# A change to a kernel

A Trainium2 kernel in Tile for eight cores. Each change is traced through the code before it is run; then its result is given, and at the end why.

## The inputs

From the reference program:

~~~python
D_MODEL = 1024
BATCH = 1
SEQ = 1024
DEPTH = 2
GRID_W = 64
CTX_LEN = 256
N_MIXERS = 2
MIXER_MLA = 0
MIXER_CONV = 1
N_HEADS = 8
QK_NOPE = 128
QK_ROPE = 64
V_HEAD = 128
Q_LORA = 256
KV_LORA = 128
CONV_W = 3
D_FF = ((8 * D_MODEL + 3 * 256 - 1) // (3 * 256)) * 256
ROPE_THETA = 10000.0
NORM_EPS = 1e-6
Q_BLOCK = 128
ATTN_SCALE = 1.0 / math.sqrt(QK_NOPE + QK_ROPE)
N_MLA_LAYERS = (DEPTH + N_MIXERS - 1) // N_MIXERS
N_CONV_LAYERS = DEPTH // N_MIXERS
kernel_name = "hybrid_mla_shortconv_dit_block"
_drawn_inputs = setup_float32
def setup_float32(seed: int = 0) -> dict:
    key = jax.random.key(0)
    ks = jax.random.split(key, 24)
    f32 = jnp.float32
    def nrm(k, shape, scale):
        return jax.random.normal(k, shape, f32) * scale
    def gain(k, shape):
        return 1.0 + 0.02 * jax.random.normal(k, shape, f32)
    d = D_MODEL
    return {
        "x": nrm(ks[0], (BATCH, SEQ, d), 1.0),
        "c": nrm(ks[1], (BATCH, d), 1.0),
        "ctx": nrm(ks[2], (BATCH, CTX_LEN, d), 1.0),
        "c_ctx": nrm(ks[3], (d,), 1.0),
        "ada_w": nrm(ks[4], (DEPTH, d, 6 * d), 0.5 * d ** -0.5),
        "ada_b": nrm(ks[5], (DEPTH, 6 * d), 0.02),
        "norm_mix": gain(ks[6], (DEPTH, d)),
        "norm_ffn": gain(ks[7], (DEPTH, d)),
        "mla_w_dq": nrm(ks[8], (N_MLA_LAYERS, d, Q_LORA), d ** -0.5),
        "mla_q_norm": gain(ks[9], (N_MLA_LAYERS, Q_LORA)),
        "mla_w_uq": nrm(ks[10], (N_MLA_LAYERS, Q_LORA, N_HEADS * (QK_NOPE + QK_ROPE)), Q_LORA ** -0.5),
        "mla_w_dkv": nrm(ks[11], (N_MLA_LAYERS, d, KV_LORA + QK_ROPE), d ** -0.5),
        "mla_kv_norm": gain(ks[12], (N_MLA_LAYERS, KV_LORA)),
        "mla_w_ukv": nrm(ks[13], (N_MLA_LAYERS, KV_LORA, N_HEADS * (QK_NOPE + V_HEAD)), KV_LORA ** -0.5),
        "mla_w_o": nrm(ks[14], (N_MLA_LAYERS, N_HEADS * V_HEAD, d), (N_HEADS * V_HEAD) ** -0.5),
        "conv_w_in": nrm(ks[15], (N_CONV_LAYERS, d, 3 * d), d ** -0.5),
        "conv_w": nrm(ks[16], (N_CONV_LAYERS, CONV_W, d), CONV_W ** -0.5),
        "conv_w_out": nrm(ks[17], (N_CONV_LAYERS, d, d), d ** -0.5),
        "ffn_w_gate": nrm(ks[18], (DEPTH, d, D_FF), d ** -0.5),
        "ffn_w_up": nrm(ks[19], (DEPTH, d, D_FF), d ** -0.5),
        "ffn_w_down": nrm(ks[20], (DEPTH, D_FF, d), D_FF ** -0.5),
        "final_norm": gain(ks[21], (d,)),
    }
def setup_float32(seed=0):
    import zlib
    import numpy as np
    out = dict(_drawn_inputs(seed))
    spreads = {}
    factors = {'ctx': 6.91,
     'norm_mix': 4.946,
     'norm_ffn': 6.331,
     'mla_q_norm': 8.0,
     'mla_kv_norm': 8.0,
     'final_norm': 2.752}
    for name, (base, spread) in spreads.items():
        noise = np.random.default_rng([zlib.crc32(name.encode()), seed]).standard_normal(out[name].shape)
        drawn = base * np.exp(spread * noise) if base else spread * noise
        out[name] = __import__('jax').numpy.asarray(drawn.astype(out[name].dtype))
    for name, factor in factors.items():
        out[name] = (out[name] * factor).astype(out[name].dtype)
    return out
def setup_inputs():
    return {k: jnp.asarray(v).astype(jnp.bfloat16) for k, v in setup_float32(0).items()}
~~~

## The kernel

This version passes the check below. Parts that the changes do not touch are left out, as marked.

~~~python
import math
import numpy as np
from concourse import bass, mybir
from concourse.masks import make_identity
from concourse.replica_groups import (
    PhysicalAddress,
    get_dma_mask_from_physical,
    logical_to_physical_core_id,
)
A8 = ("core_a", "core_b", "hbm")
DT = mybir.dt
F32, BF, HF = DT.float32, DT.bfloat16, DT.float16
ALU = mybir.AluOpType
AF = mybir.ActivationFunctionType
AX = mybir.AxisListType
PSUM = bass.MemoryType.PSUM
D, T, C, H, FF = 1024, 128, 32, 8, 2816
TC = T + C
NKEY = 8 * TC
SCALE = 1.0 / math.sqrt(192.0)
EPS = 1e-6
GROUPS = [list(range(8))]
def input_shard_spec():
    return {
        "x": (None, A8, None),
        "ctx": (None, A8, None),
        "c": (None, A8),
        "c_ctx": (A8,),
        "ada_w": (None, A8, None),
        "ffn_w_gate": (None, None, "hbm"),
        "ffn_w_up": (None, None, "hbm"),
        "ffn_w_down": (None, "hbm", None),
    }
def rope_tables():
    n = np.arange(1024)
    freqs = (10000.0 ** (-np.arange(16, dtype=np.float64) / 16)).astype(np.float32)
    row = (n // 64).astype(np.float32)[:, None] * freqs
    col = (n % 64).astype(np.float32)[:, None] * freqs
    cos = np.concatenate([np.cos(row), np.cos(row), np.cos(col), np.cos(col)], 1).T
    sin = np.concatenate([-np.sin(row), np.sin(row), -np.sin(col), np.sin(col)], 1).T
    out = np.zeros((8, 128, 448), np.float32)
    for r in range(8):
        cr, sr = cos[:, r * 128 : r * 128 + 128], sin[:, r * 128 : r * 128 + 128]
        kc = np.concatenate([cr, np.ones((64, 32))], 1)
        ks = np.concatenate([sr, np.zeros((64, 32))], 1)
        out[r, :, 0:160] = np.concatenate([kc, kc], 0)
        out[r, :, 160:320] = np.concatenate([ks, ks], 0)
        out[r, :, 320:448] = np.concatenate([cr, sr], 0)
    return out.astype(np.float32)
def kernel(tc, ins, outs):
    nc = tc.nc
    out = outs[0]
    tab_dram = nc.inline_tensor(rope_tables(), name="rope_tab")
    from contextlib import ExitStack
    SYNC = mybir.DependencyInfo(mybir.DependencyClass.Sync, mybir.DependencyReason.DATA)
    def after(dma, other):
        tc.add_manual_dep(dma.ins, other.ins.name, SYNC, reason="order of DMA queue")
    with ExitStack() as es:
        es.enter_context(tc.manual_schedule(engines=None))
        const = es.enter_context(tc.sbuf_pool(name="const", bufs=1))
        acts = es.enter_context(tc.sbuf_pool(name="acts", bufs=1))
        wk = es.enter_context(tc.sbuf_pool(name="wk", bufs=2))
        wk1 = es.enter_context(tc.sbuf_pool(name="wk1", bufs=1))
        ws = es.enter_context(tc.sbuf_pool(name="ws", bufs=9))
        es2 = es.enter_context(ExitStack())
        early = es2.enter_context(tc.sbuf_pool(name="early", bufs=1))
        cc2 = const.tile([128, 2], BF, name="cc2")
        aw0 = early.tile([128, 2048], BF, name="aw0")
        xrow = early.tile([128, 1024], BF, name="xrow")
        crow = early.tile([32, 1024], BF, name="crow")
        prmA = early.tile([96, 128], BF, name="prmA")
        prmB = early.tile([67, 128], BF, name="prmB")
        wdkv = early.tile([128, 8, 192], BF, name="wdkv")
        tab = early.tile([128, 448], F32, name="tab")
        wdq = early.tile([128, 8, 256], BF, name="wdq")
        wuq = early.tile([128, 2, 1536], BF, name="wuq")
        wukv = early.tile([128, 2048], BF, name="wukv")
        nc.sync.dma_start(out=cc2[:, 0:1], in_=ins["c"][0, :].rearrange("(p o) -> p o", o=1))
        nc.scalar.dma_start(out=aw0[:], in_=ins["ada_w"][0, :, 0:2048])
        nc.sync.dma_start(out=cc2[:, 1:2], in_=ins["c_ctx"][:].rearrange("(p o) -> p o", o=1))
        nc.scalar.dma_start(out=prmA[:], in_=ins["ada_b"].rearrange("l (n p) -> (l n) p", p=128))
        nc.sync.dma_start(out=xrow[:], in_=ins["x"][0, :, :])
        nc.scalar.dma_start(out=prmB[0:16, :], in_=ins["norm_mix"].rearrange("l (n p) -> (l n) p", p=128))
        nc.sync.dma_start(out=crow[:], in_=ins["ctx"][0, :, :])
        nc.scalar.preload_act_table_set("natural_log_exp_and_others")
        nc.sync.dma_start(out=wdkv[:], in_=ins["mla_w_dkv"][0].rearrange("(k p) n -> p k n", p=128))
        pid_sp = nc.sync.partition_id()
        ev0 = early.tile([128, 9, 32], F32, name="ev0")
        ev1 = acts.tile([128, 8, 32], F32, name="ev1")
        kvall = acts.tile([128, 2, 8, TC], HF, name="kvall")
        es3 = es.enter_context(ExitStack())
        cc = es3.enter_context(
            tc.collective(replica_groups=GROUPS, shared_outs=[ev0[:, 0:8, :], kvall[:], ev1[:]], sems=3)
        )
        idn = const.tile([128, 128], BF, name="idn")
        make_identity(nc, idn[:])
        ones = const.tile([128, 128], BF, name="ones")
        nc.vector.memset(ones[:], 1.0)
        zeros = const.tile([128, 512], BF, name="zeros")
        nc.gpsimd.memset(zeros[:], 0.0)
        eps = const.tile([128, 1], F32, name="eps")
        nc.vector.memset(eps[:], EPS)
        idh = const.tile([128, 128], HF, name="idh")
        nc.vector.tensor_copy(out=idh[:], in_=idn[:])
        ssx = early.tile([128, 4], F32, name="ssx")
        nc.vector.memset(ssx[:], 1.0)
        colA = const.tile([128, 96], F32, name="colA")
        colB = const.tile([128, 67], F32, name="colB")
        mod0 = const.tile([128, 16, 2], F32, name="mod0")
        mod1 = const.tile([128, 80], F32, name="mod1")
        nmix = [colB[:, 0:8], colB[:, 8:16]]
        nffn = [colB[:, 16:24], colB[:, 24:32]]
        fnw, qnw, kvw, cvw = colB[:, 32:40], colB[:, 40:42], colB[:, 42:43], colB[:, 43:67]
        cvd = const.tile([128, 24, 128], BF, name="cvd")
        loads = []
        def chunk(src, nk, ncol):
            t = ws.tile([128, 4096], BF, name="wst", tag="wst")
            v = t[:, 0 : nk * ncol].rearrange("p (k n) -> p k n", k=nk)
            d = nc.sync.dma_start(out=v, in_=src)
            if len(loads) >= 3:
                after(d, loads[-3])
            loads.append(d)
            return v
        def rstd_of(ss_ps, n, width):
            lnv = wk.tile([128, 160], F32, name="lnv", tag="lnv")
            nc.scalar.activation(lnv[:, 0:width], ss_ps, AF.Ln, bias=eps[:], scale=1.0 / n)
            r = wk.tile([128, 160], F32, name="rstd", tag="rstd")
            nc.scalar.activation(r[:, 0:width], lnv[:, 0:width], AF.Exp, scale=-0.5)
            return r[:, 0:width]
        GRP = ((0, 4), (4, 6), (6, 8))
        sq = wk1.tile([128, 8, T], BF, name="sq")
        xa = wk1.tile([128, 8, T], F32, name="xa")
# ... lines 133 to 145 left out
        NORM_ORDER = (0, 1, 4, 5, 6, 2, 3, 7)
        def normed(dst, Bcol, gap=None):
# ... lines 148 to 155 left out
            xr = wk1.tile([128, 8, T], F32, name="xr", tag="xr")
            def mul(k):
                nc.vector.tensor_tensor(
                    out=xr[:, k : k + 2, :], in0=xa[:, k : k + 2, :], in1=r.unsqueeze(1).to_broadcast([128, 2, T]), op=ALU.mult
                )
            def add(k):
                nc.vector.tensor_tensor(
                    out=dst[:, k : k + 2, :], in0=xr[:, k : k + 2, :],
                    in1=Bcol[:, k : k + 2].unsqueeze(2).to_broadcast([128, 2, T]), op=ALU.add,
                )
# ... lines 166 to 173 left out
        def opened(i):
            p_ = bank(i)
            nc.tensor.matmul(p_[:], lhsT=idn[:], rhs=zeros[:], start=True, stop=False, skip_group_check=True)
            return p_
        def first_tiles(ws_, ps_, src):
            for k in NORM_ORDER:
                for w_, p_ in zip(ws_, ps_):
                    for j in range(4):
                        nc.tensor.matmul(
                            p_[:, j * 128 : j * 128 + 128], lhsT=w_[:, k, j * 128 : j * 128 + 128], rhs=src[:, k, :],
                            start=False, stop=k == NORM_ORDER[7], skip_group_check=True,
                        )
        xc = acts.tile([128, 8, T], BF, name="xc")
        xA = acts.tile([128, 8, T], F32, name="xA")
        qabs = acts.tile([128, 8, T], HF, name="qabs")
        qr2 = acts.tile([128, 8, T], HF, name="qr2")
        ckvk = acts.tile([128, 10, 128], HF, name="ckvk")
        oT = acts.tile([128, 8, 128], HF, name="oT")
        qsc = const.tile([128, 2], F32, name="qsc")
        ps = es.enter_context(tc.tile_pool(name="ps", bufs=1, space=PSUM))
        def bank(i, dt=F32):
            return ps.tile(
                [128, 2048 // mybir.dt.size(dt)], dt, name=f"b{i}", tag=f"b{i}_{mybir.dt.size(dt)}", offset=i * 2048
            )
        if True:
            ce = early.tile([128, 2], F32, name="ce")
            nc.scalar.activation(ce[:], cc2[:], AF.Exp, scale=-1.0)
            nc.vector.tensor_scalar(out=ce[:], in0=ce[:], scalar1=1.0, scalar2=None, op0=ALU.add)
            cr = early.tile([128, 2], F32, name="cr")
            nc.vector.reciprocal(out=cr[:], in_=ce[:])
            cs = early.tile([128, 2], F32, name="cs")
            nc.vector.tensor_tensor(out=cs[:], in0=cc2[:], in1=cr[:], op=ALU.mult)
            c4 = const.tile([128, 2, 2], BF, name="c4")
            nc.vector.tensor_copy(out=c4[:, :, 0], in_=cs[:])
            nc.vector.tensor_tensor(out=c4[:, :, 1], in0=cs[:], in1=c4[:, :, 0], op=ALU.subtract)
            c4f = c4[:].rearrange("p a b -> p (a b)")
            pa = bank(7, F32)
            for n in range(16):
                nc.tensor.matmul(pa[:, n * 4 : n * 4 + 4], lhsT=aw0[:, n * 128 : n * 128 + 128], rhs=c4f, start=True, stop=True)
            sqj = early.tile([128, 512], BF, name="sqj")
            sqv = early.tile([128, 512], BF, name="sqv")
            def squares(row, n_, c_):
                nc.scalar.activation(sqj[0:n_, :], row[:, 0:512], AF.Square, accum_out=ssx[0:n_, c_ : c_ + 1])
                nc.vector.scalar_tensor_tensor(
                    out=sqv[0:n_, :], in0=row[:, 512:1024], scalar=1.0, in1=row[:, 512:1024], op0=ALU.mult, op1=ALU.mult,
                    accum_out=ssx[0:n_, c_ + 2 : c_ + 3],
                )
            squares(xrow, 128, 1)
            snd0 = early.tile([128, 32], F32, name="snd0")
            gate0 = nc.vector.tensor_reduce(
                out=snd0[:], in_=pa[:, 0:64].rearrange("p (n b) -> p n b", b=2), axis=AX.X, op=ALU.add
            )
            squares(crow, 32, 0)
            inc = cc.remote_dma_broadcast_einops(
                ev0[:, 0:8, :], snd0[:], remote_sem=cc.sems[0], repeat="R p f -> S p R f"
            )
            cc.wait_inc(cc.sems[0], inc, acquire=[ev0[:, 0:8, :]])
            d = nc.sync.dma_start(
                out=tab[:], in_=tab_dram[bass.ds(pid_sp, 1), :, :].rearrange("r p f -> p (r f)")
            )
            after(d, gate0)
            nc.sync.dma_start(out=wdq[:], in_=ins["mla_w_dq"][0].rearrange("(k p) n -> p k n", p=128))
            nc.sync.dma_start(out=wukv[:], in_=ins["mla_w_ukv"][0])
            nc.sync.dma_start(out=wuq[:], in_=ins["mla_w_uq"][0].rearrange("(k p) n -> p k n", p=128))
            nc.vector.tensor_tensor(out=ssx[:, 0:2], in0=ssx[:, 0:2], in1=ssx[:, 2:4], op=ALU.add)
            lnx = early.tile([128, 2], F32, name="lnx")
            nc.scalar.activation(lnx[:], ssx[:, 0:2], AF.Ln, bias=eps[:], scale=1.0 / D)
            rx = early.tile([128, 2], F32, name="rx")
            nc.scalar.activation(rx[:], lnx[:], AF.Exp, scale=-0.5)
            dg = early.tile([128, 2, 128], BF, name="dg")
            dgc = early.tile([32, 2, 32], BF, name="dgc")
            for t_, n_, r_ in ((dgc, 32, rx[0:32, 0:1]), (dg, 128, rx[:, 1:2])):
                i_ = idn[0:n_, 0:n_]
                nc.vector.tensor_scalar(out=t_[:, 0, :], in0=i_, scalar1=r_, scalar2=None, op0=ALU.mult)
                nc.vector.scalar_tensor_tensor(
                    out=t_[:, 1, :], in0=i_, scalar=r_, in1=t_[:, 0, :], op0=ALU.mult, op1=ALU.subtract
                )
            pt = bank(6, BF)
            nc.tensor.transpose(pt[:, 0:96], prmA[:], idn[0:96, 0:96])
            nc.tensor.transpose(pt[:, 128:144], prmB[0:16, :], idn[0:16, 0:16])
            nc.vector.tensor_copy(out=colA[:], in_=pt[:, 0:96])
            nc.vector.tensor_copy(out=colB[:, 0:16], in_=pt[:, 128:144])
            nc.vector.tensor_copy(
                out=ev0[:, 8, :].rearrange("p (n c) -> p n c", c=2), in_=colA[:, 0:16].unsqueeze(2).to_broadcast([128, 16, 2])
            )
            nc.vector.tensor_scalar(
                out=ev0[:, 8, 16:32], in0=ev0[:, 8, 16:32], scalar1=1.0, scalar2=None, op0=ALU.add
            )
            XRc = bank(2, F32)
            XRa = [bank(0, F32), bank(1, F32)]
            for k in range(8):
                for i in range(2):
                    nc.tensor.matmul(
                        XRc[:, k * 32 : k * 32 + 32], lhsT=crow[:, k * 128 : k * 128 + 128], rhs=dgc[:, i, :],
                        start=i == 0, stop=i == 1,
                    )
            for k in (4, 0, 5, 1, 6, 2, 7, 3):
                for i in range(2):
                    nc.tensor.matmul(
                        XRa[k // 4][:, (k % 4) * 128 : (k % 4) * 128 + 128], lhsT=xrow[:, k * 128 : k * 128 + 128],
                        rhs=dg[:, i, :], start=i == 0, stop=i == 1,
                    )
            px = bank(7, BF)
            for k in range(8):
                nc.tensor.transpose(px[:, k * 128 : k * 128 + 128], xrow[:, k * 128 : k * 128 + 128], idn[:])
            wkr = early.tile([128, 8, 2, 128], BF, name="wkr")
            for d_ in range(2):
                nc.scalar.copy(out=wkr[:, :, 0, d_ * 64 : d_ * 64 + 64], in_=wdkv[:, :, 128:192])
                src = wdkv[:, :, 128:192].rearrange("p k (g b e) -> p k g b e", g=2, b=2)
                dst = wkr[:, :, 1, d_ * 64 : d_ * 64 + 64].rearrange("p k (g b e) -> p k g b e", g=2, b=2)
                for b in range(2):
                    nc.vector.tensor_copy(out=dst[:, :, :, b, :], in_=src[:, :, :, 1 - b, :])
            nc.vector.tensor_reduce(
                out=mod0[:].rearrange("p n c -> p (n c)"), in_=ev0[:].rearrange("p r f -> p f r"), axis=AX.X, op=ALU.add
            )
            A0 = early.tile([128, 8, 2], F32, name="A0")
            nc.vector.tensor_tensor(
                out=A0[:], in0=mod0[:, 8:16, :], in1=nmix[0].unsqueeze(2).to_broadcast([128, 8, 2]), op=ALU.mult
            )
            h0 = early.tile([128, 8, TC], HF, name="h0")
            xcr = early.tile([128, 8, 32], F32, name="xcr")
            XRc = XRc[:, 0:256].rearrange("p (k t) -> p k t", k=8)
            nc.vector.tensor_tensor(
                out=xcr[:], in0=XRc, in1=A0[:, :, 1:2].to_broadcast([128, 8, 32]), op=ALU.mult
            )
            nc.vector.tensor_tensor(
                out=h0[:, :, T:TC], in0=xcr[:], in1=mod0[:, 0:8, 1:2].to_broadcast([128, 8, 32]), op=ALU.add
            )
            pk = [bank(3 + i, F32)[:, 0:160] for i in range(3)]
            KO = (4, 5, 0, 6, 1, 7, 2, 3)
            for k in KO:
                src = XRa[k // 4][:, (k % 4) * 128 : (k % 4) * 128 + 128]
                if k < 4:
                    nc.vector.tensor_scalar(
                        out=h0[:, k, 0:T], in0=src, scalar1=A0[:, k, 0:1], scalar2=mod0[:, k, 0:1],
                        op0=ALU.mult, op1=ALU.add,
                    )
                else:
                    nc.scalar.activation(h0[:, k, 0:T], src, AF.Identity, bias=mod0[:, k, 0:1], scale=A0[:, k, 0:1])
                nc.tensor.matmul(pk[0], lhsT=wdkv[:, k, 0:128], rhs=h0[:, k, :], start=k == KO[0], stop=k == KO[7])
            for j in range(2):
                for k in range(8):
                    nc.tensor.matmul(pk[1 + j], lhsT=wkr[:, k, j, :], rhs=h0[:, k, :], start=k == 0, stop=k == 7)
                if j == 0:
                    sqk = wk.tile([128, 160], BF, name="sqk", tag="sqk")
                    nc.scalar.activation(sqk[:], pk[0], AF.Square)
                    ssk = bank(6, F32)
                    nc.tensor.matmul(ssk[:, 0:TC], lhsT=ones[:], rhs=sqk[:], start=True, stop=True)
            for o_, n_, src in (
                (42, 1, ins["mla_kv_norm"][:, :]),
                (40, 2, ins["mla_q_norm"].rearrange("l (n p) -> (l n) p", p=128)),
                (16, 16, ins["norm_ffn"].rearrange("l (n p) -> (l n) p", p=128)),
                (43, 24, ins["conv_w"][0].rearrange("w (n p) -> (w n) p", p=128)),
                (32, 8, ins["final_norm"].rearrange("(n p) -> n p", p=128)),
            ):
                nc.gpsimd.dma_start(out=prmB[o_ : o_ + n_, :], in_=src)
            rk = rstd_of(ssk[:, 0:TC], 128, TC)
            nc.scalar.copy(out=xc[:].rearrange("p k t -> p (k t)"), in_=px[:])
            pt = bank(2, BF)
            nc.tensor.transpose(pt[:, 0:67], prmB[:], idn[0:67, 0:67])
            nc.vector.tensor_copy(out=colB[:, 16:67], in_=pt[:, 16:67])
            kvs = early.tile([128, 2, TC], HF, name="kvs")
            t1 = wk.tile([128, 160], F32, name="t1", tag="t1")
            nc.vector.tensor_tensor(out=t1[:], in0=pk[1], in1=tab[:, 0:160], op=ALU.mult)
            nc.vector.scalar_tensor_tensor(
                out=kvs[:, 0, :], in0=pk[0], scalar=kvw, in1=rk, op0=ALU.mult, op1=ALU.mult
            )
            t2 = wk.tile([128, 160], F32, name="t2", tag="t2")
            nc.vector.tensor_tensor(out=t2[:], in0=pk[2], in1=tab[:, 160:320], op=ALU.mult)
            gate1 = nc.vector.tensor_tensor(out=kvs[:, 1, :], in0=t1[:], in1=t2[:], op=ALU.add)
            inc = cc.remote_dma_broadcast_einops(
                kvall[:], kvs[:], remote_sem=cc.sems[1], repeat="R p a f -> S p a R f"
            )
            cc.wait_inc(cc.sems[1], inc, acquire=[kvall[:]])
            for i in range(24):
                nc.gpsimd.tensor_scalar(
                    out=cvd[:, i, :], in0=idn[:], scalar1=cvw[:, i : i + 1], scalar2=None, op0=ALU.mult
                )
            fdg = const.tile([128, 8, 128], F32, name="fdg")
            for i in range(8):
                nc.gpsimd.tensor_scalar(
                    out=fdg[:, i, :], in0=idn[:], scalar1=fnw[:, i : i + 1], scalar2=None, op0=ALU.mult
                )
            aw1 = []
            for a_, b_, n_ in ((0, 2048, 4096), (1, 0, 4096), (1, 4096, 2048)):
                aw1.append(chunk(ins["ada_w"][a_, :, b_ : b_ + n_].unsqueeze(1), 1, n_))
            after(loads[0], gate1)
            wor = ins["mla_w_o"][0].rearrange("(k p) n -> p k n", p=128)
            wo = [chunk(wor[:, j * 4 : j * 4 + 4, :], 4, 1024) for j in range(2)]
            pq = bank(0, F32)[:, 0:256].rearrange("p (j t) -> p j t", j=2)
            for j in range(2):
                for k in range(8):
                    nc.tensor.matmul(
                        pq[:, j, :], lhsT=wdq[:, k, j * 128 : j * 128 + 128], rhs=h0[:, k, 0:T], start=k == 0, stop=k == 7
                    )
            qa = early.tile([128, 2, 128], HF, name="qa")
# ... lines 370 to 373 left out
            sqq = wk.tile([128, 2, 128], BF, name="sqq", tag="sqq")
            nc.scalar.activation(sqq[:], pq, AF.Square)
            wukT = early.tile([128, 8, 128], BF, name="wukT")
# ... lines 377 to 380 left out
            wqr = early.tile([128, 2, 8, 128], BF, name="wqr")
# ... lines 382 to 388 left out
            def queries(g, pn, pr, pb):
# ... lines 390 to 396 left out
                qn = wk.tile([128, 512], HF, name="qn", tag="qn")
# ... lines 398 to 424 left out
        if True:
            kvT = kvall[:, 0].rearrange("p r t -> p (r t)")
            krT = kvall[:, 1].rearrange("p r t -> p (r t)")
            olq = acts.tile([128, 8, 128], HF, name="olq")
            olT = acts.tile([128, 8, 128], HF, name="olT")
            S, nm, prob, rl, pT, l_, Yb = {}, {}, {}, {}, {}, {}, {}
            def score(h):
                S[h] = ps.tile([128, 1536], F32, name="S", tag=f"S{h % 2}", offset=(h % 2) * 6144)
                for a, n in ((0, 512), (512, 512), (1024, 256)):
                    nc.tensor.matmul(S[h][:, a : a + n], lhsT=qabs[:, h, :], rhs=kvT[:, a : a + n], start=True, stop=False)
                    nc.tensor.matmul(S[h][:, a : a + n], lhsT=qr2[:, h, :], rhs=krT[:, a : a + n], start=False, stop=True)
            def maxi(h):
                mx = wk.tile([128, 1], F32, name="mx", tag="mx")
                nc.vector.tensor_reduce(out=mx[:], in_=S[h][:, 0:NKEY], axis=AX.X, op=ALU.max)
                nm[h] = wk.tile([128, 1], F32, name="nm", tag="nm")
                nc.vector.tensor_scalar(out=nm[h][:], in0=mx[:], scalar1=qsc[:, 1:2], scalar2=None, op0=ALU.mult)
            def expo(h):
                prob[h] = wk.tile([128, NKEY], HF, name="prob", tag="prob")
                l_[h] = wk.tile([128, 1], F32, name="l", tag="l", bufs=4)
                nc.scalar.activation(
                    prob[h][:], S[h][:, 0:NKEY], AF.Exp, bias=nm[h][:], scale=qsc[:, 0:1], accum_out=l_[h][:]
                )
            def trans(h):
                X = bank(6, HF)
# ... lines 449 to 454 left out
                pT[h] = wk.tile([128, 10, 128], HF, name="pT", tag="pT")
# ... lines 456 to 458 left out
                rl[h] = wk.tile([128, 1], F32, name="rl", tag="rl", bufs=3)
                nc.vector.reciprocal(out=rl[h][:], in_=l_[h][:])
            def pv(h):
                o_ = Yb[h][:, 512:768].bitcast(F32)
                for i in range(10):
                    nc.tensor.matmul(o_, lhsT=pT[h][:, i, :], rhs=ckvk[:, i, :], start=i == 0, stop=i == 9)
                nc.scalar.activation(olq[:, h, :], o_, AF.Identity, scale=rl[h][:])
            def values_a(g, pz):
                for i in range(4):
                    nc.tensor.transpose(pz[:, i * 128 : i * 128 + 128], olq[:, g * 4 + i, :], idh[:])
                nc.vector.tensor_copy(out=olT[:, g * 4 : g * 4 + 4, :].rearrange("p i t -> p (i t)"), in_=pz[:, 0:512])
            def values_b(g, po):
                for i in range(4):
                    h = g * 4 + i
                    nc.tensor.matmul(
                        po[:, i * 128 : i * 128 + 128], lhsT=wukv[:, h * 256 + 128 : h * 256 + 256], rhs=olT[:, h, :],
                        start=True, stop=True,
                    )
                nc.scalar.copy(out=oT[:, g * 4 : g * 4 + 4, :].rearrange("p i t -> p (i t)"), in_=po[:, 0:512])
            score(0)
            maxi(0)
            X = bank(6, F32)
            Y = bank(7, F32)
# ... lines 482 to 490 left out
            snd1 = acts.tile([128, 80], F32, name="snd1")
            def ada2(dst, a, b, o_=0):
                for n in range(a, b):
                    nc.tensor.matmul(
                        dst[:, (n - o_) * 2 : (n - o_) * 2 + 2],
                        lhsT=aw1[n // 32][:, 0, (n % 32) * 128 : (n % 32) * 128 + 128],
                        rhs=c4f[:, 0:2], start=True, stop=True,
                    )
            GI = (0, 0, 0, 0, 1, 1, 2, 2)
            def wo_y(n):
                c0 = (n - GRP[GI[n]][0]) * 128
                return B_[GI[n]][:, c0 : c0 + 128]
            def wo_part(k0, k1, ns):
                for n in ns:
                    for k in range(k0, k1):
                        nc.tensor.matmul(
                            wo_y(n), lhsT=wo[k // 4][:, k % 4, n * 128 : n * 128 + 128],
                            rhs=oT[:, k, :], start=False, stop=k == 7, skip_group_check=True,
                        )
            for j in range(8):
# ... lines 511 to 518 left out
                if j == 6:
                    values_a(0, bank(0, HF))
                    A_ = bank(2)
# ... lines 522 to 528 left out
                    )
                    cc.wait_inc(cc.sems[2], inc, acquire=[ev1[:]])
            B_ = [opened(3 + i) for i in range(3)]
            wo_part(0, 4, range(8))
# ... lines 533 to 541 left out
            Affn = const.tile([128, 2, 8], F32, name="Affn")
            Amix = const.tile([128, 8], F32, name="Amix")
            def acol(dst, s, w_):
                nc.vector.scalar_tensor_tensor(out=dst, in0=s, scalar=1.0, in1=w_, op0=ALU.add, op1=ALU.mult)
            acol(Affn[:, 0, :], mod1[:, 16:24], nffn[0])
# ... lines 547 to 551 left out
        late = es.enter_context(tc.sbuf_pool(name="late", bufs=1, reuse_waits="tile"))
        def proj(wch, src, a, b, tag):
            y = bank(tag)
            for n in range(a, b):
                for k in range(8):
                    nc.tensor.matmul(
                        y[:, (n - a) * 128 : (n - a) * 128 + 128],
                        lhsT=wch[k // 4][:, k % 4, n * 128 : n * 128 + 128],
                        rhs=src[:, k, :],
                        start=k == 0,
                        stop=k == 7,
                    )
            return y
        es4 = es.enter_context(ExitStack())
        hP = [late.tile([128, 8, T], BF, name=f"hP{i}") for i in range(2)]
        prt = [late.tile([128, 8, T], BF, name=f"prt{i}") for i in range(2)]
        ebuf = late.tile([128, 10, 16], BF, name="ebuf")
        ev2 = late.tile([128, 8, 48], F32, name="ev2")
        cc = es4.enter_context(
            tc.collective(
                replica_groups=GROUPS,
                shared_outs=[hP[0][:], hP[1][:], prt[0][:], prt[1][:], ebuf[:, 1:9, :], ev2[:]],
                sems=8,
            )
        )
        sem_h, sem_p, sem_e = cc.sems[0:2], cc.sems[2:6], cc.sems[6]
        def to_partner(dst, src, sem):
            for arm in tc.SwitchCoreId([mybir.EngineType.Pool], n=128):
                phys = logical_to_physical_core_id(arm.logical ^ 1, arm.node_id_4, trn_type="TRN2")
# ... lines 581 to 588 left out
                )
            cc.wait_inc(sem, 16, acquire=[dst])
        GN = (4, 4, 3)
        fin = late.tile([128, 8, 1024], BF, name="fin")
        def ffn(i, xT, A_next, gap=None):
# ... lines 594 to 596 left out
            hT = wk1.tile([128, 8, T], BF, name="hT", tag="hT")
# ... lines 598 to 606 left out
            if i == 0:
                inc = cc.remote_dma_broadcast_einops(
                    ev2[:], snd1[:, 32:80], remote_sem=cc.sems[7], repeat="R p f -> S p R f"
                )
                cc.wait_inc(cc.sems[7], inc, acquire=[ev2[:]])
                nc.gpsimd.memset(fin[:], 0.0)
            first_tiles(w[0], p0, hT)
            aT = late.tile([128, 2, 11, T], BF, name="aT", tag="aT")
            flip = False
            for g, half in ((0, 0), (1, 0), (0, 1), (1, 1), (2, 1), (2, 0)):
# ... lines 617 to 633 left out
                sg = wk.tile([128, 512], BF, name="sg", tag="sg")
# ... lines 635 to 649 left out
            def down(half, n0, n1, tag):
                y = bank(tag)
                for d in range(n0, n1):
                    for k in range(11):
                        nc.tensor.matmul(
                            y[:, (d - n0) * 128 : (d - n0) * 128 + 128],
                            lhsT=cd[k // 4][:, k % 4, d * 128 : d * 128 + 128],
                            rhs=aT[:, half, k, :],
                            start=k == 0,
                            stop=k == 10,
                        )
                return y
            yb = late.tile([128, 8, T], BF, name="yb", tag="yb")
# ... lines 663 to 679 left out
        def mods1(part):
            if part == 0:
                p2.append(bank(1))
                ada2(p2[0], 32, 50, 32)
            else:
                ada2(p2[0], 50, 80, 32)
                nc.vector.tensor_reduce(
                    out=snd1[:, 32:80], in_=p2[0][:, 0:96].rearrange("p (n b) -> p n b", b=2), axis=AX.X, op=ALU.add
                )
        ffn(0, xA, Amix, mods1)
        hT = wk1.tile([128, 8, T], BF, name="hT", tag="hT")
        wir = ins["conv_w_in"][0].rearrange("(k p) n -> p k n", p=128)
        pid_v = nc.vector.partition_id()
        z = late.tile([128, 8, 130], BF, name="z")
        nc.vector.memset(ebuf[:, 0, :], 0.0)
        nc.vector.memset(ebuf[:, 9, :], 0.0)
        bt = late.tile([128, 8, 128], BF, name="bt")
        def mm_in(c_, tag):
            p_ = bank(tag)[:].rearrange("p (j t) -> p j t", j=4)
            for j in range(4):
                for k in range(8):
                    nc.tensor.matmul(
                        p_[:, j, :], lhsT=c_[:, k, j * 128 : j * 128 + 128], rhs=hT[:, k, :], start=k == 0, stop=k == 7
                    )
            return p_
# ... lines 705 to 714 left out
        for g in range(2):
# ... lines 716 to 719 left out
            ct = wk1.tile([128, 4, 128], F32, name="ct", tag="ct")
            nc.scalar.copy(out=ct[:], in_=p_c)
            nc.vector.tensor_tensor(out=z[:, g * 4 : g * 4 + 4, 1:129], in0=p_x, in1=ct[:], op=ALU.mult)
        esnd = late.tile([128, 2, 8], BF, name="esnd")
        nc.vector.tensor_copy(out=esnd[:, 0, :], in_=z[:, :, 1])
        nc.vector.tensor_copy(out=esnd[:, 1, :], in_=z[:, :, 128])
        inc = cc.remote_dma_broadcast_einops(
            ebuf[:, 1:9, :], esnd[:].rearrange("p a b -> p (a b)"), remote_sem=sem_e, repeat="R p f -> S p R f"
        )
        cc.wait_inc(sem_e, inc, acquire=[ebuf[:, 1:9, :]])
        for g in range(2):
            p_b = mm_in(cb[g], g)
# ... lines 732 to 738 left out
        uT = late.tile([128, 8, 128], BF, name="uT")
# ... lines 740 to 760 left out
        ysb = late.tile([128, 1024], BF, name="ysb")
        pieces = ((0, 2), (2, 4), (4, 6), (6, 8))
        cc = es.enter_context(tc.collective(replica_groups=GROUPS, shared_outs=[fin[:]], sems=len(pieces)))
        OB = (bank(0), bank(1), bank(6))
# ... lines 765 to 785 left out
        for sends in ((0,), (1, 2, 3)):
            for arm in tc.SwitchCoreId([mybir.EngineType.Pool], n=512):
                rank = arm.logical % 8
                def phys_of(r_):
                    return logical_to_physical_core_id(arm.logical - rank + r_, arm.node_id_4, trn_type="TRN2")
                def mask(r_):
                    return get_dma_mask_from_physical(phys_of(r_), phys_of(0))
                pa_ = PhysicalAddress.from_phys(phys_of(0))
                for p_ in sends:
# ... lines 795 to 799 left out
                    if rank == 0:
                        cc.wait_inc(
                            cc.sems[p_], sum(bin(mask(r_)).count("1") for r_ in range(8)), acquire=[fin[:, :, cols]]
                        )
# ... lines 804 to 806 left out
~~~

## The check

Each version is built for the chip and then run in the instruction-level simulator with its race detector on. The run must end, and the outputs must be finite and agree with the reference within bounds. A version can fail by a data race, a semaphore race, a deadlock, NaN or inf, wrong values, a read of memory that it has not written, or a refusal by the build. The simulator fills memory that was never written with NaN and refuses most reads of bytes that still belong to an earlier tile. Tile gives a tile its slot at its first write; tiles of one tag take their slots in the order in which the code first writes them, while other ready work may be reordered; a deadlock over slots is found when the kernel is built.

## Change 1, to the kernel above

~~~diff
--- before.py
+++ after.py
@@ -46,7 +46,7 @@
         out[r, :, 0:160] = np.concatenate([kc, kc], 0)
         out[r, :, 160:320] = np.concatenate([ks, ks], 0)
         out[r, :, 320:448] = np.concatenate([cr, sr], 0)
-    return out.astype(np.float32)
+    return out.astype(np.float16)
 def kernel(tc, ins, outs):
     nc = tc.nc
     out = outs[0]
@@ -71,19 +71,20 @@
         prmA = early.tile([96, 128], BF, name="prmA")
         prmB = early.tile([67, 128], BF, name="prmB")
         wdkv = early.tile([128, 8, 192], BF, name="wdkv")
-        tab = early.tile([128, 448], F32, name="tab")
+        tab = early.tile([128, 448], HF, name="tab")
         wdq = early.tile([128, 8, 256], BF, name="wdq")
         wuq = early.tile([128, 2, 1536], BF, name="wuq")
         wukv = early.tile([128, 2048], BF, name="wukv")
         nc.sync.dma_start(out=cc2[:, 0:1], in_=ins["c"][0, :].rearrange("(p o) -> p o", o=1))
-        nc.scalar.dma_start(out=aw0[:], in_=ins["ada_w"][0, :, 0:2048])
-        nc.sync.dma_start(out=cc2[:, 1:2], in_=ins["c_ctx"][:].rearrange("(p o) -> p o", o=1))
+        nc.scalar.dma_start(out=cc2[:, 1:2], in_=ins["c_ctx"][:].rearrange("(p o) -> p o", o=1))
+        nc.sync.dma_start(out=aw0[:], in_=ins["ada_w"][0, :, 0:2048])
+        nc.scalar.preload_act_table_set("natural_log_exp_and_others")
+        nc.sync.dma_start(out=xrow[:], in_=ins["x"][0, :, :])
         nc.scalar.dma_start(out=prmA[:], in_=ins["ada_b"].rearrange("l (n p) -> (l n) p", p=128))
-        nc.sync.dma_start(out=xrow[:], in_=ins["x"][0, :, :])
+        nc.sync.dma_start(out=crow[:], in_=ins["ctx"][0, :, :])
         nc.scalar.dma_start(out=prmB[0:16, :], in_=ins["norm_mix"].rearrange("l (n p) -> (l n) p", p=128))
-        nc.sync.dma_start(out=crow[:], in_=ins["ctx"][0, :, :])
-        nc.scalar.preload_act_table_set("natural_log_exp_and_others")
-        nc.sync.dma_start(out=wdkv[:], in_=ins["mla_w_dkv"][0].rearrange("(k p) n -> p k n", p=128))
+        wdkv_r = ins["mla_w_dkv"][0].rearrange("(k p) n -> p k n", p=128)
+        nc.sync.dma_start(out=wdkv[:, 0:4, :], in_=wdkv_r[:, 0:4, :])
         pid_sp = nc.sync.partition_id()
         ev0 = early.tile([128, 9, 32], F32, name="ev0")
         ev1 = acts.tile([128, 8, 32], F32, name="ev1")
@@ -97,13 +98,21 @@
         ones = const.tile([128, 128], BF, name="ones")
         nc.vector.memset(ones[:], 1.0)
         zeros = const.tile([128, 512], BF, name="zeros")
-        nc.gpsimd.memset(zeros[:], 0.0)
+        nc.vector.memset(zeros[:], 0.0)
         eps = const.tile([128, 1], F32, name="eps")
         nc.vector.memset(eps[:], EPS)
         idh = const.tile([128, 128], HF, name="idh")
         nc.vector.tensor_copy(out=idh[:], in_=idn[:])
         ssx = early.tile([128, 4], F32, name="ssx")
         nc.vector.memset(ssx[:], 1.0)
+        for o_, n_, src in (
+            (42, 1, ins["mla_kv_norm"][:, :]),
+            (40, 2, ins["mla_q_norm"].rearrange("l (n p) -> (l n) p", p=128)),
+            (16, 16, ins["norm_ffn"].rearrange("l (n p) -> (l n) p", p=128)),
+            (43, 24, ins["conv_w"][0].rearrange("w (n p) -> (w n) p", p=128)),
+            (32, 8, ins["final_norm"].rearrange("(n p) -> n p", p=128)),
+        ):
+            nc.gpsimd.dma_start(out=prmB[o_ : o_ + n_, :], in_=src)
         colA = const.tile([128, 96], F32, name="colA")
         colB = const.tile([128, 67], F32, name="colB")
         mod0 = const.tile([128, 16, 2], F32, name="mod0")
@@ -210,48 +219,51 @@
             pa = bank(7, F32)
             for n in range(16):
                 nc.tensor.matmul(pa[:, n * 4 : n * 4 + 4], lhsT=aw0[:, n * 128 : n * 128 + 128], rhs=c4f, start=True, stop=True)
+            pt = bank(6, BF)
+            nc.tensor.transpose(pt[:, 0:96], prmA[:], idn[0:96, 0:96])
+            nc.tensor.transpose(pt[:, 128:144], prmB[0:16, :], idn[0:16, 0:16])
+            snd0 = early.tile([128, 32], F32, name="snd0")
+            gate0 = nc.vector.tensor_reduce(
+                out=snd0[:], in_=pa[:, 0:64].rearrange("p (n b) -> p n b", b=2), axis=AX.X, op=ALU.add
+            )
+            inc = cc.remote_dma_broadcast_einops(
+                ev0[:, 0:8, :], snd0[:], remote_sem=cc.sems[0], repeat="R p f -> S p R f"
+            )
+            cc.wait_inc(cc.sems[0], inc, acquire=[ev0[:, 0:8, :]])
+            d = nc.sync.dma_start(out=wdkv[:, 4:8, :], in_=wdkv_r[:, 4:8, :])
+            after(d, gate0)
+            nc.sync.dma_start(
+                out=tab[:], in_=tab_dram[bass.ds(pid_sp, 1), :, :].rearrange("r p f -> p (r f)")
+            )
+            nc.sync.dma_start(out=wdq[:], in_=ins["mla_w_dq"][0].rearrange("(k p) n -> p k n", p=128))
+            nc.sync.dma_start(out=wuq[:], in_=ins["mla_w_uq"][0].rearrange("(k p) n -> p k n", p=128))
+            nc.sync.dma_start(out=wukv[:], in_=ins["mla_w_ukv"][0])
             sqj = early.tile([128, 512], BF, name="sqj")
             sqv = early.tile([128, 512], BF, name="sqv")
-            def squares(row, n_, c_):
+            lnx = early.tile([128, 2], F32, name="lnx")
+            rx = early.tile([128, 2], F32, name="rx")
+            xs = early.tile([128, 1024], HF, name="xs")
+            cs_ = early.tile([32, 1024], HF, name="cs_")
+            def squares_a(row, n_, c_):
                 nc.scalar.activation(sqj[0:n_, :], row[:, 0:512], AF.Square, accum_out=ssx[0:n_, c_ : c_ + 1])
+            def squares_v(row, n_, c_):
                 nc.vector.scalar_tensor_tensor(
                     out=sqv[0:n_, :], in0=row[:, 512:1024], scalar=1.0, in1=row[:, 512:1024], op0=ALU.mult, op1=ALU.mult,
                     accum_out=ssx[0:n_, c_ + 2 : c_ + 3],
                 )
-            squares(xrow, 128, 1)
-            snd0 = early.tile([128, 32], F32, name="snd0")
-            gate0 = nc.vector.tensor_reduce(
-                out=snd0[:], in_=pa[:, 0:64].rearrange("p (n b) -> p n b", b=2), axis=AX.X, op=ALU.add
-            )
-            squares(crow, 32, 0)
-            inc = cc.remote_dma_broadcast_einops(
-                ev0[:, 0:8, :], snd0[:], remote_sem=cc.sems[0], repeat="R p f -> S p R f"
-            )
-            cc.wait_inc(cc.sems[0], inc, acquire=[ev0[:, 0:8, :]])
-            d = nc.sync.dma_start(
-                out=tab[:], in_=tab_dram[bass.ds(pid_sp, 1), :, :].rearrange("r p f -> p (r f)")
-            )
-            after(d, gate0)
-            nc.sync.dma_start(out=wdq[:], in_=ins["mla_w_dq"][0].rearrange("(k p) n -> p k n", p=128))
-            nc.sync.dma_start(out=wukv[:], in_=ins["mla_w_ukv"][0])
-            nc.sync.dma_start(out=wuq[:], in_=ins["mla_w_uq"][0].rearrange("(k p) n -> p k n", p=128))
-            nc.vector.tensor_tensor(out=ssx[:, 0:2], in0=ssx[:, 0:2], in1=ssx[:, 2:4], op=ALU.add)
-            lnx = early.tile([128, 2], F32, name="lnx")
-            nc.scalar.activation(lnx[:], ssx[:, 0:2], AF.Ln, bias=eps[:], scale=1.0 / D)
-            rx = early.tile([128, 2], F32, name="rx")
-            nc.scalar.activation(rx[:], lnx[:], AF.Exp, scale=-0.5)
-            dg = early.tile([128, 2, 128], BF, name="dg")
-            dgc = early.tile([32, 2, 32], BF, name="dgc")
-            for t_, n_, r_ in ((dgc, 32, rx[0:32, 0:1]), (dg, 128, rx[:, 1:2])):
-                i_ = idn[0:n_, 0:n_]
-                nc.vector.tensor_scalar(out=t_[:, 0, :], in0=i_, scalar1=r_, scalar2=None, op0=ALU.mult)
-                nc.vector.scalar_tensor_tensor(
-                    out=t_[:, 1, :], in0=i_, scalar=r_, in1=t_[:, 0, :], op0=ALU.mult, op1=ALU.subtract
-                )
-            pt = bank(6, BF)
-            nc.tensor.transpose(pt[:, 0:96], prmA[:], idn[0:96, 0:96])
-            nc.tensor.transpose(pt[:, 128:144], prmB[0:16, :], idn[0:16, 0:16])
+            def total(n_, c_):
+                nc.vector.tensor_tensor(
+                    out=ssx[0:n_, c_ : c_ + 1], in0=ssx[0:n_, c_ : c_ + 1], in1=ssx[0:n_, c_ + 2 : c_ + 3], op=ALU.add
+                )
+            def rows_rstd(n_, c_):
+                o_ = lnx[0:n_, c_ : c_ + 1]
+                nc.scalar.activation(o_, ssx[0:n_, c_ : c_ + 1], AF.Ln, bias=eps[0:n_, :], scale=1.0 / D)
+                nc.scalar.activation(rx[0:n_, c_ : c_ + 1], o_, AF.Exp, scale=-0.5)
+            squares_a(xrow, 128, 1)
             nc.vector.tensor_copy(out=colA[:], in_=pt[:, 0:96])
+            squares_v(xrow, 128, 1)
+            total(128, 1)
+            rows_rstd(128, 1)
             nc.vector.tensor_copy(out=colB[:, 0:16], in_=pt[:, 128:144])
             nc.vector.tensor_copy(
                 out=ev0[:, 8, :].rearrange("p (n c) -> p n c", c=2), in_=colA[:, 0:16].unsqueeze(2).to_broadcast([128, 16, 2])
@@ -259,30 +271,21 @@
             nc.vector.tensor_scalar(
                 out=ev0[:, 8, 16:32], in0=ev0[:, 8, 16:32], scalar1=1.0, scalar2=None, op0=ALU.add
             )
-            XRc = bank(2, F32)
-            XRa = [bank(0, F32), bank(1, F32)]
-            for k in range(8):
-                for i in range(2):
-                    nc.tensor.matmul(
-                        XRc[:, k * 32 : k * 32 + 32], lhsT=crow[:, k * 128 : k * 128 + 128], rhs=dgc[:, i, :],
-                        start=i == 0, stop=i == 1,
-                    )
-            for k in (4, 0, 5, 1, 6, 2, 7, 3):
-                for i in range(2):
-                    nc.tensor.matmul(
-                        XRa[k // 4][:, (k % 4) * 128 : (k % 4) * 128 + 128], lhsT=xrow[:, k * 128 : k * 128 + 128],
-                        rhs=dg[:, i, :], start=i == 0, stop=i == 1,
-                    )
             px = bank(7, BF)
             for k in range(8):
                 nc.tensor.transpose(px[:, k * 128 : k * 128 + 128], xrow[:, k * 128 : k * 128 + 128], idn[:])
-            wkr = early.tile([128, 8, 2, 128], BF, name="wkr")
-            for d_ in range(2):
-                nc.scalar.copy(out=wkr[:, :, 0, d_ * 64 : d_ * 64 + 64], in_=wdkv[:, :, 128:192])
-                src = wdkv[:, :, 128:192].rearrange("p k (g b e) -> p k g b e", g=2, b=2)
-                dst = wkr[:, :, 1, d_ * 64 : d_ * 64 + 64].rearrange("p k (g b e) -> p k g b e", g=2, b=2)
-                for b in range(2):
-                    nc.vector.tensor_copy(out=dst[:, :, :, b, :], in_=src[:, :, :, 1 - b, :])
+            for o_ in (384, 0):
+                n_ = 640 if o_ else 384
+                nc.vector.tensor_scalar(
+                    out=xs[:, o_ : o_ + n_], in0=xrow[:, o_ : o_ + n_], scalar1=rx[:, 1:2], scalar2=None, op0=ALU.mult
+                )
+            XR = [bank(0, HF), bank(1, HF)]
+            for k in (3, 4, 5, 6, 7, 0, 1, 2):
+                nc.tensor.transpose(XR[k > 2][:, k * 128 : k * 128 + 128], xs[:, k * 128 : k * 128 + 128], idh[:])
+            squares_a(crow, 32, 0)
+            squares_v(crow, 32, 0)
+            total(32, 0)
+            rows_rstd(32, 0)
             nc.vector.tensor_reduce(
                 out=mod0[:].rearrange("p n c -> p (n c)"), in_=ev0[:].rearrange("p r f -> p f r"), axis=AX.X, op=ALU.add
             )
@@ -290,61 +293,68 @@
             nc.vector.tensor_tensor(
                 out=A0[:], in0=mod0[:, 8:16, :], in1=nmix[0].unsqueeze(2).to_broadcast([128, 8, 2]), op=ALU.mult
             )
+            nc.vector.tensor_scalar(out=cs_[:], in0=crow[:], scalar1=rx[0:32, 0:1], scalar2=None, op0=ALU.mult)
+            XRc = bank(2, HF)
+            for k in range(8):
+                nc.tensor.transpose(XRc[:, k * 32 : k * 32 + 32], cs_[:, k * 128 : k * 128 + 128], idh[0:32, 0:32])
             h0 = early.tile([128, 8, TC], HF, name="h0")
             xcr = early.tile([128, 8, 32], F32, name="xcr")
             XRc = XRc[:, 0:256].rearrange("p (k t) -> p k t", k=8)
-            nc.vector.tensor_tensor(
-                out=xcr[:], in0=XRc, in1=A0[:, :, 1:2].to_broadcast([128, 8, 32]), op=ALU.mult
-            )
-            nc.vector.tensor_tensor(
-                out=h0[:, :, T:TC], in0=xcr[:], in1=mod0[:, 0:8, 1:2].to_broadcast([128, 8, 32]), op=ALU.add
-            )
-            pk = [bank(3 + i, F32)[:, 0:160] for i in range(3)]
-            KO = (4, 5, 0, 6, 1, 7, 2, 3)
-            for k in KO:
-                src = XRa[k // 4][:, (k % 4) * 128 : (k % 4) * 128 + 128]
-                if k < 4:
+            def h0_tile(k):
+                src = XR[k > 2][:, k * 128 : k * 128 + 128]
+                if k < 3:
                     nc.vector.tensor_scalar(
                         out=h0[:, k, 0:T], in0=src, scalar1=A0[:, k, 0:1], scalar2=mod0[:, k, 0:1],
                         op0=ALU.mult, op1=ALU.add,
                     )
                 else:
                     nc.scalar.activation(h0[:, k, 0:T], src, AF.Identity, bias=mod0[:, k, 0:1], scale=A0[:, k, 0:1])
-                nc.tensor.matmul(pk[0], lhsT=wdkv[:, k, 0:128], rhs=h0[:, k, :], start=k == KO[0], stop=k == KO[7])
-            for j in range(2):
-                for k in range(8):
-                    nc.tensor.matmul(pk[1 + j], lhsT=wkr[:, k, j, :], rhs=h0[:, k, :], start=k == 0, stop=k == 7)
-                if j == 0:
-                    sqk = wk.tile([128, 160], BF, name="sqk", tag="sqk")
-                    nc.scalar.activation(sqk[:], pk[0], AF.Square)
-                    ssk = bank(6, F32)
-                    nc.tensor.matmul(ssk[:, 0:TC], lhsT=ones[:], rhs=sqk[:], start=True, stop=True)
-            for o_, n_, src in (
-                (42, 1, ins["mla_kv_norm"][:, :]),
-                (40, 2, ins["mla_q_norm"].rearrange("l (n p) -> (l n) p", p=128)),
-                (16, 16, ins["norm_ffn"].rearrange("l (n p) -> (l n) p", p=128)),
-                (43, 24, ins["conv_w"][0].rearrange("w (n p) -> (w n) p", p=128)),
-                (32, 8, ins["final_norm"].rearrange("(n p) -> n p", p=128)),
-            ):
-                nc.gpsimd.dma_start(out=prmB[o_ : o_ + n_, :], in_=src)
-            rk = rstd_of(ssk[:, 0:TC], 128, TC)
-            nc.scalar.copy(out=xc[:].rearrange("p k t -> p (k t)"), in_=px[:])
+            for k in (3, 0, 4, 1, 5, 6, 7):
+                h0_tile(k)
+            nc.vector.tensor_tensor(
+                out=xcr[:], in0=XRc, in1=A0[:, :, 1:2].to_broadcast([128, 8, 32]), op=ALU.mult
+            )
+            nc.vector.tensor_tensor(
+                out=h0[:, :, T:TC], in0=xcr[:], in1=mod0[:, 0:8, 1:2].to_broadcast([128, 8, 32]), op=ALU.add
+            )
+            h0_tile(2)
+            wks = early.tile([128, 8, 2, 2, 16], BF, name="wks")
+            src = wdkv[:, :, 128:192].rearrange("p k (g b e) -> p k g b e", g=2, b=2)
+            for b in range(2):
+                nc.vector.tensor_copy(out=wks[:, :, :, b, :], in_=src[:, :, :, 1 - b, :])
+            wks = wks[:].rearrange("p k g b e -> p k (g b e)")
+            pk = [bank(3 + i, F32)[:, 0:160] for i in range(3)]
+            KO = (3, 0, 4, 1, 5, 6, 7, 2)
+            def twice(ap):
+                return ap.unsqueeze(1).to_broadcast([128, 2, 64])
+            for k in KO:
+                st = dict(start=k == KO[0], stop=k == KO[7])
+                nc.tensor.matmul(pk[0], lhsT=wdkv[:, k, 0:128], rhs=h0[:, k, :], **st)
+                nc.tensor.matmul(pk[1], lhsT=twice(wdkv[:, k, 128:192]), rhs=h0[:, k, :], **st)
+            sqk = wk.tile([128, 160], BF, name="sqk", tag="sqk")
+            nc.scalar.activation(sqk[:], pk[0], AF.Square)
+            for k in range(8):
+                nc.tensor.matmul(pk[2], lhsT=twice(wks[:, k, :]), rhs=h0[:, k, :], start=k == 0, stop=k == 7)
+            ssk = bank(6, F32)
+            nc.tensor.matmul(ssk[:, 0:TC], lhsT=ones[:], rhs=sqk[:], start=True, stop=True)
             pt = bank(2, BF)
             nc.tensor.transpose(pt[:, 0:67], prmB[:], idn[0:67, 0:67])
+            rk = rstd_of(ssk[:, 0:TC], 128, TC)
             nc.vector.tensor_copy(out=colB[:, 16:67], in_=pt[:, 16:67])
             kvs = early.tile([128, 2, TC], HF, name="kvs")
             t1 = wk.tile([128, 160], F32, name="t1", tag="t1")
             nc.vector.tensor_tensor(out=t1[:], in0=pk[1], in1=tab[:, 0:160], op=ALU.mult)
-            nc.vector.scalar_tensor_tensor(
-                out=kvs[:, 0, :], in0=pk[0], scalar=kvw, in1=rk, op0=ALU.mult, op1=ALU.mult
-            )
             t2 = wk.tile([128, 160], F32, name="t2", tag="t2")
             nc.vector.tensor_tensor(out=t2[:], in0=pk[2], in1=tab[:, 160:320], op=ALU.mult)
-            gate1 = nc.vector.tensor_tensor(out=kvs[:, 1, :], in0=t1[:], in1=t2[:], op=ALU.add)
+            nc.vector.tensor_tensor(out=kvs[:, 1, :], in0=t1[:], in1=t2[:], op=ALU.add)
+            gate1 = nc.vector.scalar_tensor_tensor(
+                out=kvs[:, 0, :], in0=pk[0], scalar=kvw, in1=rk, op0=ALU.mult, op1=ALU.mult
+            )
             inc = cc.remote_dma_broadcast_einops(
                 kvall[:], kvs[:], remote_sem=cc.sems[1], repeat="R p a f -> S p a R f"
             )
             cc.wait_inc(cc.sems[1], inc, acquire=[kvall[:]])
+            nc.scalar.copy(out=xc[:].rearrange("p k t -> p (k t)"), in_=px[:])
             for i in range(24):
                 nc.gpsimd.tensor_scalar(
                     out=cvd[:, i, :], in0=idn[:], scalar1=cvw[:, i : i + 1], scalar2=None, op0=ALU.mult
~~~

### Trace

1. The hunks in order.
 - `rope_tables` returns float16.
 - `tab` becomes HF; cc2, aw0, xrow, crow, prmA and prmB loads change queue or order; `wdkv` loads as `[:, 0:4, :]` now and `[:, 4:8, :]` later.
 - `zeros` memset goes to VectorE; five gpsimd loads of `prmB[16:67]` move to the front.
 - `pt` transposes and the first broadcast move ahead of the squares; `after(d, gate0)` now holds the second wdkv half; wuq and wukv swap.
 - Square sums split by row set, with new `xs` and `cs_` (HF); `dg`, `dgc` go.
 - `XR` in banks 0 and 1 and `XRc` in bank 2 become HF transposes.
 - `wkr` is replaced by `wks` and `twice(...)`; K order, `gate1` and the `xc` copy move.

2. Table dtype. The DRAM table and `tab` are both fp16, so the sync DMA does not cast, which the Trainium skill allows only from GpSimd. The read `in1=tab[:, 0:160]` takes its dtype from the tile; output t1 stays F32. Entries lie in [-1, 1], so the added relative error is about 2^-12. Reads of columns 320:448 are in left-out lines.

3. Is any part of `wdkv` read before loading? Slots 0-3 come from the first DMA, 4-7 from the one after gate0. The `wks` copies read k 0..7, and the first matmul (k=3) follows in the text. Both loads are traced earlier, so Tile's waits cover them. gate0 needs `pa`, which needs aw0 and cc2, and neither depends on the second half. No circle.

4. `prmB`. Row ranges are 0:16 (scalar), then 42:43, 40:42, 16:32, 43:67, 32:40: together 0..66 with no gap or overlap. The early transpose reads only 0:16; the later one, `prmB[:]`, comes after all six loads in the text. Removing the old loop takes no wait away. Columns 16:67 of colB are filled before `kvw` is used in gate1.

5. Row sums. ssx is set to 1.0 on all rows. For x: ACT writes column 1, VectorE column 3, `total(128, 1)` adds 3 into 1, and Ln/Exp write rx[:, 1]. For ctx the columns are 0 and 2 on rows 0:32. Reads of `rx[:, 1:2]` and `rx[0:32, 0:1]` match exactly; rows 32..127 of rx column 0 are never written, but are they read? `cs_` uses only 0:32, and `eps[0:n_, :]` matches in length. Closed.

6. `xs` coverage. Trip o_=384 writes 384:1024 (n_=640), trip o_=0 writes 0:384. The transpose for k=3 reads 384:512, k=7 reads 896:1024, k=2 reads 256:384: all written. Normalised rows are a few units in size, so fp16 does not overflow.

7. Transposes into PSUM. A bank of HF has 1024 columns, 2048 bytes. `XR[k > 2]` puts k=3..7 in bank 1 at 384..1023 and k=0..2 in bank 0 at 0..383; `h0_tile` uses the same expression. Inputs, `idh` and outputs are all HF. For ctx, `[32, 128]` against `idh[0:32, 0:32]` gives 32 columns at k*32, ending at 256. The Trainium skill's PSUM page says a 2-byte transpose writes pairs as words, right where runs are even and 4-byte aligned: 128 and 32 columns satisfy that.

8. Bank conflicts and slots. ACT reads bank 1 only, VectorE banks 0 and 2. Could transposes still be filling those banks? Same-tile dependencies order them, and Tile serialises same-bank pairs of two engines within a tile. `XRc` and the second `pt` share tag b2_2: xcr's multiply, the last XRc read, precedes the pt transpose in the text. `ssk` in bank 6 follows the colA and colB copies. `pa` in bank 7 is last read by gate0's reduce before `px`. `pq` in bank 0 follows every h0 tile.

9. Accumulation. pk[0], pk[1] and pk[2] are banks 3, 4 and 5. With KO, start comes at k=3 and stop at k=2, visiting all of 0..7; pk[0] and pk[1] interleave, but a start in bank 3 cannot clear bits in bank 4. Each matmul reads `h0[:, k, :]`, 160 columns: 0:128 from h0_tile, 128:160 from the ctx add. All eight tiles, 3,0,4,1,5,6,7 then 2, are written first.

10. Is `twice` a legal stationary operand? `[128, 64]` becomes `[128, 2, 64]` with steps 0 and 1: 128 columns, partitions still from dim 0 as the SBUF page requires. The output of 128 partitions by 160 columns fits. Column j and j+64 repeat the same weight, which is what both halves of wkr held. For the swapped half, wks holds (g, b, e) with source 1-b, as wkr did. A zero step names no partition and only repeats a read; the Trainium skill does not say that a stationary operand may not do so. That leaves some builder uncertainty.

11. Queue circles. VectorE: total(128,1) waits for ACT's square, ACT's Ln waits for total, xs waits for rx. PE waits for xs and then cs_; cs_ waits for ACT's ctx Exp, which stands before any h0 tile on ACT. ACT's h0 tiles wait for mod0, needing the broadcast already issued. ACT's sqk waits for pk[0], whose h0 tiles precede it. The chain runs forward.

12. `gate1` is now the kvs[:, 0] write; the sender reads all of kvs, so both writers are awaited. The kvall wait count is still `inc`. `px` lives until the later xc copy on ACT, traced before any printed later use of bank 7; bank use inside `queries` is partly left out.

13. Space in the early pool: xs 2048, cs_ 2048 and wks 1024 are added; wkr 4096, dg 512, dgc 128 and 896 of tab go. Net is minus 512 bytes. No printed line still uses a removed name.

14. Precision. One fp16 rounding of x·rstd stands before h0, itself fp16, in place of the two-term BF diagonal. With gains near 8 on both latents the scores are large, so this widens error somewhat, but on the scale of roundings already present in h0, kvs and qabs.

15. Weighing: no fault was found. The riskiest new access is `lhsT=twice(wks[:, k, :])`; its bytes are closed by the two `wks` copies and its 128 columns by `to_broadcast([128, 2, 64])`. Remaining doubts are a builder refusal of that operand, then accuracy. A pass is expected.

Verdict before the run: it passes the check (chance of passing: 84 in 100).

### Result

The version was refused by the build.

~~~text
AssertionError: matmul: the stationary operand (lhsT) lowers to [[1536, 128], [0, 2], [1, 64]], which must be a [K, M] pattern with exactly one free dimension (got 3 dims including the partition dim); slice or rearrange lhsT so its free dims merge (the compiler back end: "RHS AP can only have one free dimension")
~~~

## Trying a fix

The build refuses a stationary operand lowered to [[1536, 128], [0, 2], [1, 64]]. The partition step 1536 is a row of `wdkv`, 8 * 192 elements, so the message belongs to `lhsT=twice(wdkv[:, k, 128:192])`. `twice` gives 2 copies at step 0 of 64 columns at step 1; these cannot merge, while lhsT may have exactly one free dimension. `lhsT=twice(wks[:, k, :])` has the same slip and would be refused next. Step 10 only doubted this form. The change set it off by replacing `wkr`'s stored 128 columns. A repair must supply both halves as contiguous columns. `aw0` has 2048 BF columns, exactly 8 * 2 * 128, and its last printed reads feed `pa`, so reusing it needs no new space.

~~~diff
--- before.py
+++ after.py
@@ -319,21 +319,21 @@
             )
             h0_tile(2)
-            wks = early.tile([128, 8, 2, 2, 16], BF, name="wks")
+            wkr = aw0[:].rearrange("p (k j m) -> p k j m", k=8, j=2)
             src = wdkv[:, :, 128:192].rearrange("p k (g b e) -> p k g b e", g=2, b=2)
-            for b in range(2):
-                nc.vector.tensor_copy(out=wks[:, :, :, b, :], in_=src[:, :, :, 1 - b, :])
-            wks = wks[:].rearrange("p k g b e -> p k (g b e)")
+            for d_ in range(2):
+                nc.scalar.copy(out=wkr[:, :, 0, d_ * 64 : d_ * 64 + 64], in_=wdkv[:, :, 128:192])
+                dst = wkr[:, :, 1, d_ * 64 : d_ * 64 + 64].rearrange("p k (g b e) -> p k g b e", g=2, b=2)
+                for b in range(2):
+                    nc.vector.tensor_copy(out=dst[:, :, :, b, :], in_=src[:, :, :, 1 - b, :])
             pk = [bank(3 + i, F32)[:, 0:160] for i in range(3)]
             KO = (3, 0, 4, 1, 5, 6, 7, 2)
-            def twice(ap):
-                return ap.unsqueeze(1).to_broadcast([128, 2, 64])
             for k in KO:
                 st = dict(start=k == KO[0], stop=k == KO[7])
                 nc.tensor.matmul(pk[0], lhsT=wdkv[:, k, 0:128], rhs=h0[:, k, :], **st)
-                nc.tensor.matmul(pk[1], lhsT=twice(wdkv[:, k, 128:192]), rhs=h0[:, k, :], **st)
+                nc.tensor.matmul(pk[1], lhsT=wkr[:, k, 0, :], rhs=h0[:, k, :], **st)
             sqk = wk.tile([128, 160], BF, name="sqk", tag="sqk")
             nc.scalar.activation(sqk[:], pk[0], AF.Square)
             for k in range(8):
-                nc.tensor.matmul(pk[2], lhsT=twice(wks[:, k, :]), rhs=h0[:, k, :], start=k == 0, stop=k == 7)
+                nc.tensor.matmul(pk[2], lhsT=wkr[:, k, 1, :], rhs=h0[:, k, :], start=k == 0, stop=k == 7)
             ssk = bank(6, F32)
             nc.tensor.matmul(ssk[:, 0:TC], lhsT=ones[:], rhs=sqk[:], start=True, stop=True)
~~~

Each stationary slice is now one run of 128 columns, which the assertion accepts, with the weights that the passing version held. The copies into `aw0` come after the matmuls into `pa` in the text, so Tile makes them wait, and no space is added. The new risk is a left-out line that still reads `aw0`. Faults of change 1 that the refusal hid, in the fp16 transposes, bank reuse or accuracy, weigh more. Chance of passing: 85 in 100.

The patched version passed the check.

The run confirms that contiguous 128-column slices in `aw0` cure the fault, and that the rest of change 1 passes the check; the patched version was not run on a chip. It gives up reading the rope weights straight from `wdkv` and the smaller `wks`: `pk[1]` now waits for two ScalarE copies, and VectorE makes four swapped copies in place of two. No run tested the two replaced operands apart. The try was too strict in saying that a repair must supply both halves as contiguous columns: the assertion asks only for exactly one free dimension, and two 64-column operands, one for each half of the output partitions, would have that form too, though no run tried them.

## Why change 1 failed

The rule comes from the build's assertion: after lowering, a stationary operand is a `[K, M]` pattern with exactly one free dimension. Where the inner step is 1, as here, two free dims of more than one element merge only if the outer step equals the length of the inner run, which here would be 64. Before the change, `wkr` held the repeated columns as stored data, so each `wkr[:, k, j, :]` was one run of 128.

On a chip. The build refuses this version, so no program exists and nothing reaches a chip.

The trace in hindsight. Step 10 went wrong. It asked whether `twice` is a legal stationary operand, wrote out its steps 0 and 1, counted 128 columns, and then took having found no rule against it as near permission. The steps it had written already show two free dims that cannot merge. That the earlier code stored the 64 columns twice in `wkr` was a hint that the repeated view might not be accepted as it stood. The Trainium skill's TensorE page speaks of one column step for the weights, though for fast weight load only.

Step 15 named `twice(wks[:, k, :])` as riskiest, but the operand met first is the one read from `wdkv`. It closed the bytes and the column count and left a builder refusal as a doubt, without checking the form of the pattern on which that refusal turns.

Step 2 understates the table's rounding: fp16 has 10 fraction bits, so the relative bound is about 2^-11, not 2^-12. Step 13's sum holds for change 1, with 5120 bytes added and 5632 removed; the patched version also drops the 1024 bytes of `wks`.

To carry over. When a change passes a broadcast or multi-dim view as `lhsT`, write its lowered [step, count] pairs and check that the free dims merge into one; a step of 0 before a run of 64 does not. Store the doubled columns first, or split the matmul so that each stationary operand has one free dimension.
